# A change to a kernel

A Trainium2 kernel in raw Bass. Each change is traced through the code before it is run; then its result is given, and at the end why.

## The inputs

From the reference program:

~~~python
D_MODEL = 1024
BATCH = 1
SEQ = 512
DEPTH = 1
GDN_HEADS = 8
GDN_HEAD_DIM = 128
GDN_WIDTH = GDN_HEADS * GDN_HEAD_DIM
GDN_CHUNK = 64
CONV_K = 5
DIL_GROUPS = ((128, 1), (512, 4), (2048, 16))
DIL_N_GROUPS = 3
DIL_HEADS_PER_GROUP = 4
DIL_HEADS = DIL_N_GROUPS * DIL_HEADS_PER_GROUP
DIL_HEAD_DIM = 128
DIL_WIDTH = DIL_HEADS * DIL_HEAD_DIM
DIL_OUT_WIDTH = DIL_HEADS_PER_GROUP * DIL_HEAD_DIM
DIL_BLOCK = 64
REL_BUCKETS = 32
REL_MAX_DIST = 1024
D_FF = 4 * D_MODEL
EPS = 1e-6
NEG = -1e30
C_QA = 0
C_KA = C_QA + GDN_WIDTH
C_VA = C_KA + GDN_WIDTH
C_ZA = C_VA + GDN_WIDTH
C_AF = C_ZA + GDN_WIDTH
C_AB = C_AF + GDN_HEADS
C_BF = C_AB + GDN_HEADS
C_BB = C_BF + GDN_HEADS
C_QB = C_BB + GDN_HEADS
C_KB = C_QB + DIL_WIDTH
C_VB = C_KB + DIL_WIDTH
C_GA = C_VB + DIL_WIDTH
C_GB = C_GA + D_MODEL
IN_COLS = C_GB + D_MODEL
DEPTH_2 = 2
GRID_W = 64
ROPE_THETA = 10000.0
HEAD_DIM = 64
BLOCK = 128
WINDOW = 128
A_HEADS = 6
A_KV_HEADS = 2
B_HEADS = 6
B_KV_HEADS = 2
C_HEADS = 4
def setup_inputs(seed=0):
    out = dict(first_inputs(seed))
    for name, value in second_inputs(seed + 1).items():
        if name != "x":
            out[name + "_2"] = value
    return out
def setup_inputs(seed=0):
    import zlib
    import numpy as np
    out = dict(_drawn_inputs(seed))
    spreads = {}
    factors = {'norm_g_2': 8.0,
     'a_q_norm_2': 8.0,
     'a_k_norm_2': 8.0,
     'b_sink_2': 8.0,
     'c_q_norm_2': 8.0,
     'c_kv_norm_2': 8.0,
     'final_g_2': 2.668}
    for name, (base, spread) in spreads.items():
        noise = np.random.default_rng([zlib.crc32(name.encode()), seed]).standard_normal(out[name].shape)
        drawn = base * np.exp(spread * noise) if base else spread * noise
        out[name] = __import__('jax').numpy.asarray(drawn.astype(out[name].dtype))
    for name, factor in factors.items():
        out[name] = (out[name] * factor).astype(out[name].dtype)
    return out
~~~

## The kernel

This version passes the check below. Parts that the changes do not touch are left out, as marked.

~~~python
from contextlib import ExitStack
import math
import numpy as np
import concourse.bass as bass
from concourse import mybir
F32 = mybir.dt.float32
F32R = mybir.dt.float32r
ALU = mybir.AluOpType
ACT = mybir.ActivationFunctionType
AX = mybir.AxisListType.X
P = 128
S = 512
TT = S // P
D = 1024
KO = D // P
FF = 4 * D
EPS = 1e-6
# ... lines 18 to 22 left out
LAYERS = 2
RAW_SLOTS = 4
SPLIT_SLOTS = 3
SLOT = KO * 256
BANKS = 8
# ... lines 28 to 41 left out
    for half in range(2):
        out += [(f"GA{half}", KO, 512), (f"WA{half}", KO, 512), (f"GB{half}", KO, 512), (f"WB{half}", 4, 512)]
    out += [(f"WO{i}", KO, 512) for i in range(2)]
    for hf in range(2):
# ... lines 46 to 77 left out
    for at, rel, ok in ((0, o1, np.abs(o1) <= 64), (1024, o2 * 4, np.abs(o2) <= 64),
                        (1280, o2 * 4, (o2 % 4 == 0) & (np.abs(o2) <= 4 * 64))):
# ... lines 80 to 98 left out
    row, col = i[:, None], i[None, :]
    ident = np.eye(P, dtype=np.float32)
# ... lines 101 to 105 left out
        low = ((row // b) % 2 == 1) & (col // b == row // b - 1)
# ... lines 107 to 110 left out
    tabs = []
# ... lines 112 to 131 left out
def build(nc, xT, cols, base, gdnc, tabs, wgate, relb, sel, small, wts, out, scratch, old):
    subs = sub_list()
    offs = np.concatenate([[0], np.cumsum([P * k * n for _, _, k, n in subs])])
    table, banks, frees = {}, {}, {}
    known, old_banks, old_frees = old if old else ({}, {}, {})
    ctx = ExitStack()
    with ctx:
        def sb(name, shape):
            return ctx.enter_context(nc.sbuf_tensor(name, shape, F32))
        def sem(name):
            return ctx.enter_context(nc.semaphore(name))
        psum = [ctx.enter_context(nc.psum_tensor(f"bank{i}", [P, 512], F32)) for i in range(BANKS)]
# ... lines 144 to 149 stand in the diff
            def stage(self, s, barrier=True):
                i = STAGES.index(s)
                if i and self.who != "pool":
                    table[("end", STAGES[i - 1], self.who)] = (sems[STAGES[i - 1], self.who], self.n)
                self.sem, self.n = sems[s, self.who], 0
                for w in ("pe", "act", "dve"):
                    if i and barrier:
                        self.wait_ge(*at(("end", STAGES[i - 1], w)))
                if s == "zgate" and barrier:
                    self.wait_ge(*at(("end", "gdn", "pool")))
            def last(self):
                return self.sem, self.n
            def wait_ge(self, s, v):
                if v > self.seen.get(s.name, 0):
                    self.seen[s.name] = v
                    self.eng.wait_ge(s, v)
            def did(self, *labels, free=None):
                self.n += 1
                for l in labels:
                    assert l not in table, l
                    table[l] = (self.sem, self.n)
                if free:
                    frees.setdefault(free, []).append((self.sem, self.n))
                return self.sem, 1
        def at(label):
            if not known:
                return psum_sem, 0
            s, v = known[label]
            return byname[s], v
        byname = {s.name: s for s in sems.values()}
        psum_sem = sems["load", "pe"]
        XH = [ctx.enter_context(nc.sbuf_tensor(f"x_part{i}", [P, KO, S], F32R)) for i in range(2)]
# ... lines 182 to 185 left out
        BASE = sb("BASE", [P, 3 * P])
        COL = sb("COL", [P, NCOL])
        ident, ones, bones = (BASE[:, i * P:(i + 1) * P] for i in range(3))
        STAT = sb("STAT", [P, 8 * 64 + 1])
        def wk(at, *shape):
            n = int(np.prod(shape))
            v = WK[:, at:at + n]
            if len(shape) == 2:
                return v.rearrange("p (a b) -> p a b", b=shape[1])
            if len(shape) == 3:
                return v.rearrange("p (a b c) -> p a b c", b=shape[1], c=shape[2])
            return v
        def col(name, i=0, n=1):
            a = COLS[name][0] + i
            return COL[:, a:a + n]
        def parts(name, at, *shape):
            n = int(np.prod(shape))
            out = []
            for i in range(2):
                t = nc.alloc_sbuf_tensor_at(name=f"{name}{i}", shape=[P, *shape], dtype=F32R, offset=wk_base + 4 * (at + i * n))
                out.append(t)
            return out
        XT = wk(8192, KO, S)
# ... lines 209 to 240 left out
        out_done = sem("out_done")
# ... lines 242 to 256 left out
        def weights(chunk, c):
            i = next(i for i, (n, c0, k, m) in enumerate(subs) if n == chunk and c0 <= c < c0 + m)
            _, c0, k, n = subs[i]
            q["pe"].wait_ge(*at(("split", i)))
            return [w.rearrange("p (k n) -> p k n", n=n) for w in (high_part(i), low_part(i))], c - c0, i
        rounded = [0]
        def ahead(chunk=None, c=0, upto=None):
            act = q["act"]
            if upto is None:
                upto = next(i for i, (n, c0, k, m) in enumerate(subs) if n == chunk and c0 <= c < c0 + m) + SPLIT_SLOTS
                if upto < first_after_gdn + SPLIT_SLOTS:
                    upto = min(upto, first_after_gdn - 1)
            while rounded[0] <= min(upto, len(subs) - 1):
                i = rounded[0]
                if i >= SPLIT_SLOTS:
                    act.wait_ge(*at(("subfree", i - SPLIT_SLOTS)))
                act.wait_ge(*at(("w", i)))
                act.eng.activation(high_part(i), raw_part(i), ACT.Copy).then_inc(*act.did(("hi", i)))
                rounded[0] += 1
        def used(i):
            table[("subfree", i)] = q["pe"].last()
        block = ctx.enter_context(nc.Block())
        q = {}
        def job(name, pool=range(BANKS)):
            pe = q["pe"]
            turn = turns.get(tuple(pool), 0)
            turns[tuple(pool)] = turn + 1
            bank = pool[turn % len(pool)]
            for s, v in old_frees.get(tenant.get(bank), []):
                pe.wait_ge(byname[s], v)
            if known and bank in tenant:
                assert tenant[bank] in old_frees, ("never freed", tenant[bank])
            tenant[bank] = name
            banks[name] = bank
            return psum[bank]
        turns, tenant = {}, {}
        def ps(name):
            return psum[old_banks.get(name, 0)]
        def fm(name, chunk, c0, src, bank=None, start=True, stop=True, need=None):
            pe = q["pe"]
            W, c, i = weights(chunk, c0)
            b = bank if bank is not None else job(name)
            kn = len(src[0])
            for k in range(kn):
                if need:
                    pe.wait_ge(*at(need(k)))
                for n, (w, x) in enumerate(((0, 0), (0, 1), (1, 0))):
                    mm = pe.eng.matmul(b[:, :], W[w][:, k, c:c + P], src[x][k], start=start and k == 0 and n == 0,
                                       stop=stop and k == kn - 1 and n == 2)
            mm.then_inc(*pe.did(*([("pe", name)] if stop else [])))
            used(i)
        def tm(bank, lo, chunk, c0, n, src, labels=()):
            pe = q["pe"]
            W, c, i = weights(chunk, c0)
            for k in range(KO):
                for j, (w, x) in enumerate(((0, 0), (1, 0), (0, 1))):
                    mm = pe.eng.matmul(bank[:, lo:lo + n], src[x](k), W[w][:, k, c:c + n], start=k == 0 and j == 0,
                                       stop=k == KO - 1 and j == 2)
            mm.then_inc(*pe.did(*labels))
            used(i)
# ... lines 317 to 327 stand in the diff
            SQ = norm_mem(nm)[0]
            for k in range(n):
# ... lines 330 to 336 stand in the diff
                for done in need(k):
                    act.wait_ge(*done)
# ... lines 339 to 342 left out
            act.eng.activation(STAT[:, 512:513], col("one"), ACT.Ln).then_inc(*act.did())
            act.wait_ge(*at(("pe", nm)))
            act.eng.activation(RSB, ps(nm)[:, :], ACT.Ln, bias=col("eps"), scale=1.0 / D)\
# ... lines 346 to 356 stand in the diff
            def low(k):
# ... lines 358 to 372 stand in the diff
        GC_ = wk(12288, 18 * P)
        QF = wk(14592, HEADS, S)
        KF = wk(18688, HEADS, S)
        VTOK = wk(22784, TT, HEADS, P)
        KTOK = wk(26880, TT, HEADS, P)
        OTOK = wk(30976, TT, HEADS, P)
# ... lines 379 to 386 left out
        WGS = parts("w_gate_part", 19200, KO, 32)
        GF = wk(19712, S)
# ... lines 389 to 407 left out
        def gates_sum_pe():
# ... lines 409 to 412 left out
            for t in range(TT):
# ... lines 414 to 416 left out
                mm = pe.eng.matmul(b[:, 64 + t * 16:64 + t * 16 + 16], ones, Gg[:, t, :], start=True, stop=True)
            mm.then_inc(*pe.did(("pe", "gc")))
        def load_act():
            act = q["act"]
            act.stage("load")
            act.wait_ge(*at("const"))
            def arrived(k):
# ... lines 424 to 430 stand in the diff
            act.eng.activation(EA, col("a_log", 0, 16), ACT.Exp).then_inc(*act.did("ea"))
# ... lines 432 to 535 left out
                    act.eng.activation(RS2[:, i, :], ps(("ss", c, i))[:, :], ACT.Ln, bias=col("eps"))\
# ... lines 537 to 556 left out
                    act.eng.activation(SQ2[:, i, :], dst_tile(c, i), ACT.Square).then_inc(*act.did(("sq", c, i)))
# ... lines 558 to 615 left out
                    .then_inc(*dve.did(("scaled", c, i), *([("ktile", c, i)] if c >= 2 else [])))
        T_, U_, P_, A_, QM_ = range(5)
# ... lines 618 to 903 left out
        QB = wk(26880, 3, S)
        KB = wk(28416, 3, S)
        VB = wk(29952, TT, 3 * P)
        LG = wk(31488, 2, 768)
        PT = wk(33024, 2, 768)
        BI = wk(34560, 2, 768)
        BR = wk(12288, 1536)
        VF = wk(12288, 3, S)
# ... lines 912 to 1103 left out
                V.tensor_scalar(DST[:, n, 1:2], DST[:, n, 0:1], -1.0, None, ALU.mult).then_inc(*dve.did(("nm", n)))
            def scaled(n):
                dve.wait_ge(*at(("pr", n)))
                V.reciprocal(DRI[:, n:n + 1], DST[:, n, 2:3]).then_inc(*dve.did())
                dve.wait_ge(*dve.last())
                V.tensor_scalar(LG[:, n % 2, :], LG[:, n % 2, :], DRI[:, n:n + 1], None, ALU.mult).then_inc(*dve.did(("pn", n)))
# ... lines 1110 to 1162 left out
        def merge_dve():
# ... lines 1164 to 1166 left out
            for half in range(2):
# ... lines 1168 to 1172 left out
                for i in range(4):
# ... lines 1174 to 1177 left out
                    V.tensor_tensor(TM[:, i, :], TM[:, i, :], SG[:, i, :], ALU.add).then_inc(*dve.did(("mg", half, 1, i)))
                for i in range(4):
                    dve.wait_ge(*at(("mgh", half, i)))
# ... lines 1181 to 1230 stand in the diff
                    for i in range(4):
                        fm(("f2", hf, 4 * half + i), f"F2{hf}{half}{kb}", i * P, [[x[:, kb * KO + k, :] for k in range(KO)] for x in FT],
                           bank=bs[i], start=kb == 0, stop=kb == 1, need=lambda k: ("fl", hf, kb * KO + k))
        def ff_act(hf):
            act = q["act"]
            act.stage(f"ff{hf + 1}")
            for j in range(HF):
                act.wait_ge(*at(("relu", hf, j)))
                act.eng.activation(FT[0][:, j, :], RL[:, j % 4, :], ACT.Square).then_inc(*act.did(("fh", hf, j)))
                if j % 2:
# ... lines 1241 to 1248 stand in the diff
            dve.stage(f"ff{hf + 1}")
            def low(j):
                r = RL[:, j % 4, :]
                dve.wait_ge(*at(("fh", hf, j)))
                V.tensor_tensor(r, r, r, ALU.mult).then_inc(*dve.did())
                dve.wait_ge(*dve.last())
# ... lines 1255 to 1261 stand in the diff
            for k in range(KO):
# ... lines 1263 to 1283 stand in the diff
        UQ = SMALL[:, 0:768].rearrange("p (k n) -> p k n", k=2)
        UKV = SMALL[:, 768:1280]
        LST = wk(36864, 256)
        QKF = wk(15360, 8, S)
        CQ = wk(19456, 4, S)
        CK = wk(21504, 4, S)
# ... lines 1290 to 1295 stand in the diff
        LGP = SQL
        SC_A, SC_C = 64 ** -0.5, 96 ** -0.5
        def attention_heads():
# ... lines 1299 to 1305 left out
            for h in range(4):
                out.append((CQ[0:96, h, :], CK[0:96, h, :], 256 + 64 * h, 768 + 64 * h, SC_C, "C", h))
            return [out[i] for i in (12, 6, 0, 7, 1, 8, 2, 13, 9, 3, 10, 4, 14, 11, 5, 15)]
# ... lines 1309 to 1330 stand in the diff
                pe.wait_ge(*at((L, "qn", i)))
                b = job((L, "rot", i))
                E.matmul(b[:, :], tab("ra") if i < 4 else tab("rb"), QKF[:, i, :], start=True, stop=True).then_inc(*pe.did(("pe", (L, "rot", i))))
# ... lines 1334 to 1387 left out
            def av(n, t):
# ... lines 1389 to 1394 left out
                for j, k in enumerate(ks):
                    mm = E.matmul(ob[:, t * 64:(t + 1) * 64], PTB[:, t % 2, j * P:(j + 1) * P], VT2[:, k, vc:vc + 64], start=j == 0, stop=j == len(ks) - 1)
# ... lines 1397 to 1406 left out
            for j in range(KO):
                b = job((L, "mt", j))
                pe.wait_ge(*at((L, "otm")))
                for t in range(TT):
# ... lines 1411 to 1432 stand in the diff
                act.wait_ge(*at(("pe", (L, "ass", i))))
                A.activation(RSL[:, i, :], ps((L, "ass", i))[:, :], ACT.Ln, bias=col("eps"), scale=1.0 / 64).then_inc(*act.did(free=(L, "ass", i)))
# ... lines 1435 to 1455 stand in the diff
                act.wait_ge(*at((L, "anorm")))
                A.activation(RSL[:, i, :], ps((L, "css", i))[:, :], ACT.Ln, bias=col("eps"), scale=1.0 / m).then_inc(*act.did(free=(L, "css", i)))
            act.wait_ge(*act.last())
            for i in range(2):
# ... lines 1460 to 1466 stand in the diff
                A.activation(CQ[0:96, h, :], ps((L, "uq", h))[0:96, :], ACT.Copy).then_inc(*act.did((L, "cqc", h), free=(L, "uq", h)))
# ... lines 1468 to 1470 left out
            for t in range(TT):
                act.wait_ge(*at(("pe", (L, "uv", t))))
                A.activation(VT2[:, t, 256:512], ps((L, "uv", t))[:, 0:256], ACT.Copy).then_inc(*act.did(free=(L, "uv", t)))
            for g in range(2):
# ... lines 1475 to 1481 stand in the diff
            steps = len(heads) * TT
            for i in range(steps + 2):
                if i < steps:
# ... lines 1485 to 1492 left out
                    src = LGB[:, t, 0:w] if kind == "B" else ps((L, "l", n, t))[:, 0:w]
# ... lines 1494 to 1496 left out
                    if t == TT - 1 and kind == "B":
                        A.activation(LST[:, 32 + 4 * (n % 2):36 + 4 * (n % 2)], LST[:, 8 * (n % 2) + 4:8 * (n % 2) + 8], ACT.Exp,
                                     bias=col("sink", 6 * l + h)).then_inc(*act.did((L, "esink", n)))
                if i >= 2 and i % 2 == 0:
# ... lines 1501 to 1510 stand in the diff
                e.wait_ge(*at((L, "av", *((n, t - 2) if t >= 2 else (n - 1, t + 2)))))
            w = P * (4 if heads[n][5] != "B" else 2 if t in (0, 3) else 3)
            dst, src = PTB[:, t % 2, 0:w], ps((L, "pt", n, t))[:, 0:w]
            ins = e.eng.activation(dst, src, ACT.Copy) if e.who == "act" else e.eng.tensor_copy(dst, src)
            ins.then_inc(*e.did((L, "ptc", n, t), free=(L, "pt", n, t)))
        LGB = CL.rearrange("p a b -> p (a b)")[:, 0:12 * P].rearrange("p (a b) -> p a b", b=3 * P)
        def lay_dve(l):
# ... lines 1518 to 1526 stand in the diff
                g = col("aqn" if i < 3 else "akn", l)
# ... lines 1528 to 1533 stand in the diff
                V.tensor_tensor(dst[0:m], dst[0:m], c[0:m], ALU.mult).then_inc(*dve.did())
                dve.wait_ge(*dve.last())
                V.tensor_tensor(dst[0:m], dst[0:m], tmp[0:m], ALU.add).then_inc(*dve.did(*lab))
            for i in range(4):
                dve.wait_ge(*at(("pe", (L, "ass", i))))
# ... lines 1539 to 1544 stand in the diff
                g = col("cqn", 2 * l + i) if i < 2 else col("ckvn", l)
                V.scalar_tensor_tensor(out=CL[0:m, i, :], in0=CL[0:m, i, :], scalar=g[0:m], in1=RSL[0:m, i // 2, :], op0=ALU.mult, op1=ALU.mult)\
# ... lines 1547 to 1576 left out
                V.tensor_reduce(mx, src, AX, ALU.max).then_inc(*dve.did(**({} if kind == "B" else dict(free=(L, "l", n, t)))))
# ... lines 1578 to 1581 left out
                    V.tensor_scalar(nm, mx, -1.0, None, ALU.mult).then_inc(*dve.did((L, "nm", n, t)))
                else:
                    V.tensor_scalar(nm, mx, -sc, None, ALU.mult).then_inc(*dve.did((L, "nm", n, t)))
# ... lines 1585 to 1601 left out
            for i in range(steps + 6):
# ... lines 1603 to 1606 left out
                if i >= 5 and (i - 5) % TT == TT - 1:
# ... lines 1608 to 1620 stand in the diff
            eng.dma_start(COL[:, :], cols).then_inc(const_in, 16)
            for i in range(KO // 2):
                eng.dma_start(XT[:, 2 * i:2 * i + 2, :], xT.rearrange("(k p) s -> p k s", p=P)[:, 2 * i:2 * i + 2, :]).then_inc(x_in[i], 16)
# ... lines 1624 to 1626 left out
            for i, (_, _, k, n) in enumerate(subs):
# ... lines 1628 to 1632 left out
                src = wts[int(offs[i]):int(offs[i + 1])].rearrange("(p n) -> p n", p=P)
# ... lines 1634 to 1637 left out
        def _(eng):
# ... lines 1639 to 1647 left out
            ff_pe(1)
# ... lines 1649 to 1655 stand in the diff
            load_act()
# ... lines 1657 to 1663 left out
            ff_act(1)
# ... lines 1665 to 1674 stand in the diff
            load_dve()
# ... lines 1676 to 1682 left out
            ff_dve(1)
# ... lines 1684 to 1690 stand in the diff
            def low(i):
                pool.wait_ge(*at(("hi", i)))
                eng.tensor_tensor(low_part(i), raw_part(i), high_part(i).bitcast(F32), ALU.subtract).then_inc(w_split, 1)
            for i in range(first_after_gdn):
# ... lines 1695 to 1702 stand in the diff
              relb=(BUCKETS + 1, 12), sel=(BUCKETS + 1, 1536), small=(LAYERS, P, 1280))
def make_program(new):
    old = None
    for _ in range(2):
# ... lines 1707 to 1716 left out
    A = np.asarray
# ... lines 1718 to 1725 left out
    get = {}
# ... lines 1727 to 1735 left out
        for kb in range(4):
            get[f"F2{kb // 2}{i}{kb % 2}"] = w_ff2[kb * D:(kb + 1) * D, i * 512:(i + 1) * 512]
    for hh in range(4):
        for nm, c in (("q", C_QB), ("k", C_KB), ("v", C_VB)):
# ... lines 1740 to 1774 left out
    base, gdnc, tabs = shape_constants()
# ... lines 1776 to 1782 left out
    return dict(xT=np.ascontiguousarray(A(x)[0].T), cols=cols, base=base, gdnc=gdnc, tabs=tabs, wgate=tiled(w_in[:, C_AF:C_QB]).reshape(P, KO * 32),
                relb=np.concatenate([A(rel_bias), np.ones((1, 12), np.float32)], 0), sel=bias_selectors(), small=small, wts=wts)
# ... lines 1785 to 1791 left out
~~~

## The check

Each version is built for the chip and then run in the instruction-level simulator with its race detector on. The run must end, and the outputs must be finite and agree with the reference within bounds. A version can fail by a data race, a semaphore race, a deadlock, NaN or inf, wrong values, a read of memory that it has not written, or a refusal by the build. The simulator fills memory that was never written with NaN and refuses most reads of bytes that still belong to an earlier tile.

## Change 1, to the kernel above

~~~diff
--- before.py
+++ after.py
@@ -144,6 +144,7 @@
         STAGES = ["load", "qkv", "gdn", "zgate", "dil", "merge", "proj", "ff1", "ff2", "lay0", "lay1"]
         sems = {(s, e): sem(f"{s}_{e}_done") for s in STAGES for e in ("pe", "act", "dve")}
         sems["gdn", "pool"] = sem("gdn_pool_done")
+        sems["proj", "pool"] = sem("row_factors_done")
         class Queue:
             def __init__(self, eng, who):
                 self.eng, self.who, self.seen, self.n = eng, who, {}, 0
@@ -317,11 +318,8 @@
         HTS = [[x[:, k, :] for k in range(KO)] for x in XH]
         def tokens(t):
             return [lambda k, x=x: x[:, k, t * P:(t + 1) * P] for x in XH]
-        NORM_AT = dict(load=(14592, 16640, 17152), proj=(12288, 35072, 35584), ff2=(12288, 35072, 35584),
-                       lay=(12288, 14336, 29696), final=(12288, 14336, 29696))
         def norm_mem(nm):
-            a, b, c = NORM_AT[{"n1": "load", "npost": "proj", "nmlp": "proj", "npost2": "ff2", "nf": "final"}.get(nm, "lay")]
-            return wk(a, 4, S), wk(b, S), wk(c, 2, S)
+            return wk(14592, 4, S), wk(16640, S), wk(17152, 2, S)
         def pe_norm(nm, n=KO):
             pe = q["pe"]
             b = job(nm)
@@ -330,7 +328,7 @@
                 pe.wait_ge(*at((nm, "sq", k)))
                 pe.eng.matmul(b[:, :], ones, SQ[:, k % 4, :], start=k == 0, stop=k == n - 1)\
                     .then_inc(*pe.did((nm, "sqused", k), *([("pe", nm)] if k == n - 1 else [])))
-        def act_norm(nm, src, need=lambda k: (), n=KO, split=False, before_sum=lambda: None):
+        def act_norm(nm, src, need=lambda k: (), n=KO, before_sum=lambda: None):
             act = q["act"]
             SQ, RSB, _ = norm_mem(nm)
             for k in range(n):
@@ -346,11 +344,10 @@
                 .then_inc(*act.did(free=nm))
             act.wait_ge(*act.last())
             act.eng.activation(RSB, RSB, ACT.Exp, scale=-0.5).then_inc(*act.did((nm, "rs")))
-            if split:
-                for k in range(KO):
-                    act.wait_ge(*at((nm, "tmp", k)))
-                    act.eng.activation(XH[0][:, k, :], norm_mem(nm)[2][:, k % 2, :], ACT.Copy).then_inc(*act.did((nm, "hi", k)))
-        def dve_norm(nm, src, wcol, dst=None):
+            for k in range(KO):
+                act.wait_ge(*at((nm, "tmp", k)))
+                act.eng.activation(XH[0][:, k, :], norm_mem(nm)[2][:, k % 2, :], ACT.Copy).then_inc(*act.did((nm, "hi", k)))
+        def dve_norm(nm, src, wcol):
             dve = q["dve"]
             _, RSB, TMP = norm_mem(nm)
             dve.wait_ge(*at((nm, "rs")))
@@ -358,15 +355,117 @@
                 dve.wait_ge(*at((nm, "hi", k)))
                 dve.eng.tensor_tensor(XH[1][:, k, :], TMP[:, k % 2, :], XH[0][:, k, :].bitcast(F32), ALU.subtract).then_inc(*dve.did((nm, "h", k)))
             for k in range(KO):
-                if dst is None and k >= 2:
+                if k >= 2:
                     low(k - 2)
                     dve.wait_ge(*dve.last())
-                o = dst[:, k, :] if dst is not None else TMP[:, k % 2, :]
-                dve.eng.scalar_tensor_tensor(out=o, in0=src[:, k, :], scalar=col(wcol, k), in1=RSB,
+                dve.eng.scalar_tensor_tensor(out=TMP[:, k % 2, :], in0=src[:, k, :], scalar=col(wcol, k), in1=RSB,
                                              op0=ALU.mult, op1=ALU.mult).then_inc(*dve.did((nm, "tmp", k)))
-            if dst is None:
-                low(KO - 2)
-                low(KO - 1)
+            low(KO - 2)
+            low(KO - 1)
+        ROWS = {nm: STAT[:, 16 * i:16 * i + 16] for i, nm in enumerate(("npost", "nmlp", "npost2", "lay0", "lay1", "nf"))}
+        HALF = STAT[:, 120:124]
+        def squares(nm):
+            a = {"npost": 12288, "nmlp": 18688, "npost2": 12288, "lay0": 25600, "lay1": 25600, "nf": 12288}[nm]
+            return wk(a, 4 if nm in ("npost", "npost2", "nf") else KO, S)
+        def total(nm):
+            return wk(35072, S) if nm in ("npost", "npost2") else wk(14336, S) if nm == "nf" else squares(nm)[:, 0, :]
+        def act_square(nm, k, src):
+            act = q["act"]
+            SQ = squares(nm)
+            n = SQ.shape[1]
+            if k >= n:
+                act.wait_ge(*at((nm, "added", max(k - n, 1))))
+            act.eng.activation(SQ[:, k % n, :], src, ACT.Square, scale=D ** -0.5).then_inc(*act.did((nm, "sq", k)))
+        def dve_add(nm, k):
+            dve = q["dve"]
+            SQ, ACC = squares(nm), total(nm)
+            n = SQ.shape[1]
+            dve.wait_ge(*at((nm, "sq", k)))
+            if k == 1:
+                dve.wait_ge(*at((nm, "sq", 0)))
+            else:
+                dve.wait_ge(*at((nm, "added", k - 1)))
+            dve.eng.tensor_tensor(ACC, SQ[:, 0, :] if k == 1 else ACC, SQ[:, k % n, :], ALU.add).then_inc(*dve.did((nm, "added", k)))
+        def pe_rows(nm, last_apart):
+            pe = q["pe"]
+            b = job((nm, "rows"))
+            SQ = squares(nm)
+            terms = [(total(nm), (nm, "added", KO - 1 - last_apart))]
+            if last_apart:
+                terms.append((SQ[:, (KO - 1) % SQ.shape[1], :], (nm, "sq", KO - 1)))
+            for j, (x, ready) in enumerate(terms):
+                pe.wait_ge(*at(ready))
+                for t in range(TT):
+                    mm = pe.eng.matmul(b[:, 4 * j + t:4 * j + t + 1], x[:, t * P:(t + 1) * P], ones[:, 0:1], start=True, stop=True)
+                mm.then_inc(*pe.did(("pe", (nm, "sum", j))))
+        def dve_rows(nm, last_apart):
+            dve = q["dve"]
+            b = ps((nm, "rows"))
+            R = ROWS[nm]
+            dve.wait_ge(*at(("pe", (nm, "sum", int(last_apart)))))
+            if last_apart:
+                dve.eng.scalar_tensor_tensor(out=R[:, 0:4], in0=b[:, 0:4], scalar=EPS, in1=b[:, 4:8], op0=ALU.add, op1=ALU.add).then_inc(*dve.did((nm, "ss")))
+            else:
+                dve.eng.tensor_scalar(R[:, 0:4], b[:, 0:4], EPS, None, ALU.add).then_inc(*dve.did((nm, "ss")))
+        def pool_rows(nm):
+            pool = q["pool"]
+            pool.wait_ge(*at((nm, "ss")))
+            pool.eng.tensor_tensor(ROWS[nm][:, 8:12], ROWS[nm][:, 0:4], HALF, ALU.pow).then_inc(*pool.did((nm, "rows")))
+        def pe_spread(nm):
+            pe = q["pe"]
+            b = psum[banks[(nm, "rows")]]
+            pe.wait_ge(*at((nm, "rows")))
+            for t in range(TT):
+                mm = pe.eng.matmul(b[:, t * P:(t + 1) * P], ROWS[nm][:, 8 + t:9 + t].broadcast_to([P, P]), ident, start=True, stop=True)
+            mm.then_inc(*pe.did(("pe", (nm, "rs"))))
+        def act_spread(nm, dst):
+            act = q["act"]
+            act.wait_ge(*at(("pe", (nm, "rs"))))
+            act.eng.activation(dst, ps((nm, "rows"))[:, :], ACT.Copy).then_inc(*act.did((nm, "rs"), free=(nm, "rows")))
+        def late_high(nm, k, wcol, need):
+            act = q["act"]
+            act.wait_ge(*need)
+            act.eng.activation(XH[0][:, k, :], XT[:, k, :], ACT.Copy, scale=col(wcol, k)).then_inc(*act.did((nm, "hi", k)))
+        def late_low(nm, k, wcol):
+            dve = q["dve"]
+            dve.wait_ge(*at((nm, "hi", k)))
+            dve.eng.scalar_tensor_tensor(out=XH[1][:, k, :], in0=XT[:, k, :], scalar=col(wcol, k), in1=XH[0][:, k, :].bitcast(F32),
+                                         op0=ALU.mult, op1=ALU.subtract).then_inc(*dve.did((nm, "h", k)))
+        def residual_dve(nm, new, src, wcol, gain):
+            dve = q["dve"]
+            V = dve.eng
+            dve.wait_ge(*at(("pe", (nm, "rs"))))
+            RS = ps((nm, "rows"))[:, :]
+            for k in range(KO):
+                y = src[:, k, :]
+                if gain:
+                    op = V.scalar_tensor_tensor(out=y, in0=y, scalar=col(gain, k), in1=RS, op0=ALU.mult, op1=ALU.mult)
+                else:
+                    dve.wait_ge(*at((nm, "y", k)))
+                    op = V.tensor_tensor(y, y, RS, ALU.mult)
+                op.then_inc(*dve.did(free=(nm, "rows") if k == KO - 1 else None))
+                dve.wait_ge(*dve.last())
+                V.tensor_tensor(XT[:, k, :], XT[:, k, :], y, ALU.add).then_inc(*dve.did((nm, "x", k)))
+                if k:
+                    late_low(new, k - 1, wcol)
+            late_low(new, KO - 1, wcol)
+            for k in range(1, KO):
+                dve_add(new, k)
+        def fm4(names, chunk, src, need):
+            pe = q["pe"]
+            halves = [weights(chunk, c) for c in (0, 256)]
+            bs = [job(n) for n in names]
+            for k in range(len(src[0])):
+                pe.wait_ge(*at(need(k)))
+                for j, b in enumerate(bs):
+                    W, c, _ = halves[j // 2]
+                    c = j % 2 * P
+                    for n, (w, x) in enumerate(((0, 0), (0, 1), (1, 0))):
+                        mm = pe.eng.matmul(b[:, :], W[w][:, k, c:c + P], src[x][k], start=k == 0 and n == 0,
+                                           stop=k == len(src[0]) - 1 and n == 2)
+            mm.then_inc(*pe.did(*[("pe", n) for n in names]))
+            for _, _, i in halves:
+                used(i)
         GT = wk(18432, TT, 32)
         WRKG = [[wk(g * 2560 + i * 512, 4, P) for i in range(5)] for g in range(4)]
         ST = wk(10240, 4, 4, P)
@@ -424,7 +523,7 @@
                 if k == 6:
                     ahead(upto=0)
                 return [(x_in[k // 2], 16)]
-            act_norm("n1", XT, need=arrived, split=True, before_sum=lambda: ahead(upto=1))
+            act_norm("n1", XT, need=arrived, before_sum=lambda: ahead(upto=1))
         def gates_act():
             act = q["act"]
             a, e1, l1 = SM[0], SM[1], SM[2]
@@ -1181,50 +1280,55 @@
                     V.tensor_tensor(MG[1][:, 4 * half + i, :], TM[:, i, :], MG[0][:, 4 * half + i, :].bitcast(F32), ALU.subtract)\
                         .then_inc(*dve.did(("mgl", 4 * half + i)))
         Y = wk(14592, KO, S)
-        def res_act(nm, jobs):
-            act = q["act"]
-            def copy(k):
-                act.wait_ge(*at(("pe", jobs[k])))
-                act.eng.activation(Y[:, k, :], ps(jobs[k])[:, :], ACT.Copy).then_inc(*act.did((nm, "y", k), free=jobs[k]))
-                if k % 2:
-                    ahead(f"WO{k // 4}", (k - 1) % 4 * P)
-                return [act.last()]
-            act_norm(nm, Y, need=copy)
-        def res_dve(nm, wcol):
-            dve = q["dve"]
-            V = dve.eng
-            RSB = norm_mem(nm)[1]
-            dve.wait_ge(*at((nm, "rs")))
-            for k in range(KO):
-                V.scalar_tensor_tensor(out=Y[:, k, :], in0=Y[:, k, :], scalar=col(wcol, k), in1=RSB, op0=ALU.mult, op1=ALU.mult).then_inc(*dve.did())
-                dve.wait_ge(*dve.last())
-                V.tensor_tensor(XT[:, k, :], XT[:, k, :], Y[:, k, :], ALU.add).then_inc(*dve.did((nm, "x", k)))
         def proj_pe():
             pe = q["pe"]
             pe.stage("proj", barrier=False)
             for i in range(KO):
                 fm(("wo", i), f"WO{i // 4}", i % 4 * P, [[x[:, k, :] for k in range(KO)] for x in MG],
                    need=lambda k: ("mgl", k))
-            pe_norm("npost")
-            pe_norm("nmlp")
+            pe_rows("npost", True)
+            pe_spread("npost")
         def proj_act():
-            q["act"].stage("proj")
-            res_act("npost", [("wo", k) for k in range(KO)])
-            act_norm("nmlp", XT, need=lambda k: [at(("npost", "x", k))], split=True)
+            act = q["act"]
+            act.stage("proj")
+            for k in range(KO):
+                act.wait_ge(*at(("pe", ("wo", k))))
+                act_square("npost", k, ps(("wo", k))[:, :])
+                act.eng.activation(Y[:, k, :], ps(("wo", k))[:, :], ACT.Copy, scale=col("ln_mix_post", k))\
+                    .then_inc(*act.did(("npost", "y", k), free=("wo", k)))
+                if k % 2 and k < KO - 1:
+                    ahead(f"WO{k // 4}", (k - 1) % 4 * P)
+            for k in range(KO):
+                late_high("nmlp", k, "ln_mlp_pre", at(("npost", "x", k)))
+                act_square("nmlp", k, XT[:, k, :])
+            ahead("WO1", 2 * P)
+            act_spread("nmlp", RSM)
         def proj_dve():
-            q["dve"].stage("proj")
-            q["dve"].wait_ge(*at("x1"))
-            res_dve("npost", "ln_mix_post")
-            dve_norm("nmlp", XT, "ln_mlp_pre")
+            dve = q["dve"]
+            dve.stage("proj")
+            dve.wait_ge(*at("x1"))
+            for k in range(1, KO - 1):
+                dve_add("npost", k)
+            dve_rows("npost", True)
+            residual_dve("npost", "nmlp", Y, "ln_mlp_pre", None)
+            dve_rows("nmlp", False)
         HF = FF // P // 2
         FT = parts("f_part", 14592, HF, S)
         RL = wk(12288, 4, S)
         Y2 = wk(30976, KO, S)
+        RSM = wk(35584, S)
         def ff_pe(hf):
             pe = q["pe"]
             pe.stage(f"ff{hf + 1}", barrier=False)
+            if hf == 0:
+                fm4([("f1", 0, j) for j in range(4)], "F10", HTS, lambda k: ("nmlp", "h", k))
             for j in range(HF):
-                fm(("f1", hf, j), f"F1{(hf * HF + j) // 4}", j % 4 * P, HTS, need=lambda k: ("nmlp", "h", k))
+                if hf or j >= 4:
+                    fm(("f1", hf, j), f"F1{(hf * HF + j) // 4}", j % 4 * P, HTS)
+                if hf == 0 and j == 4:
+                    pe_rows("nmlp", False)
+                if hf == 0 and j == 5:
+                    pe_spread("nmlp")
             for half in range(2):
                 bs = [job(("f2", hf, 4 * half + i)) for i in range(4)]
                 for kb in range(2):
@@ -1241,8 +1345,16 @@
                     ahead(f"F1{(hf * HF + j) // 4}", (j - 1) % 4 * P)
             for half in range(2):
                 for kb in range(2):
-                    ahead(f"F2{hf}{half}{kb}", 0)
-                    ahead(f"F2{hf}{half}{kb}", 256)
+                    if hf and kb:
+                        for i in range(4):
+                            k = 4 * half + i
+                            act.wait_ge(*at(("y2", k)))
+                            act_square("npost2", k, Y2[:, k, :])
+                            if i % 2 and k < KO - 1:
+                                ahead(f"F2{hf}{half}{kb}", i // 2 * 256)
+                    else:
+                        ahead(f"F2{hf}{half}{kb}", 0)
+                        ahead(f"F2{hf}{half}{kb}", 256)
         def ff_dve(hf):
             dve = q["dve"]
             V = dve.eng
@@ -1255,7 +1367,9 @@
                 V.tensor_tensor(FT[1][:, j, :], r, FT[0][:, j, :].bitcast(F32), ALU.subtract).then_inc(*dve.did(("fl", hf, j)))
             for j in range(HF):
                 dve.wait_ge(*at(("pe", ("f1", hf, j))))
-                V.tensor_scalar(RL[:, j % 4, :], ps(("f1", hf, j))[:, :], 0.0, None, ALU.max).then_inc(*dve.did(("relu", hf, j), free=("f1", hf, j)))
+                dve.wait_ge(*at(("nmlp", "rs")))
+                V.scalar_tensor_tensor(out=RL[:, j % 4, :], in0=ps(("f1", hf, j))[:, :], scalar=0.0, in1=RSM,
+                                       op0=ALU.max, op1=ALU.mult).then_inc(*dve.did(("relu", hf, j), free=("f1", hf, j)))
                 if j:
                     low(j - 1)
             low(HF - 1)
@@ -1263,21 +1377,21 @@
                 dve.wait_ge(*at(("pe", ("f2", hf, k))))
                 if hf:
                     V.tensor_tensor(Y2[:, k, :], ps(("f2", hf, k))[:, :], Y2[:, k, :], ALU.add).then_inc(*dve.did(("y2", k), free=("f2", hf, k)))
+                    if 2 <= k:
+                        dve_add("npost2", k - 1)
                 else:
                     V.tensor_copy(Y2[:, k, :], ps(("f2", hf, k))[:, :]).then_inc(*dve.did(free=("f2", hf, k)))
         def ffn_pe():
-            pe_norm("npost2")
+            pe_rows("npost2", True)
+            pe_spread("npost2")
         def ffn_act():
-            act_norm("npost2", Y2, need=lambda k: [at(("y2", k))])
+            for k in range(KO):
+                late_high("lay0", k, "norm_g0", at(("npost2", "x", k)))
+                act_square("lay0", k, XT[:, k, :])
+            ahead("F2111", 256)
         def ffn_dve():
-            dve = q["dve"]
-            V = dve.eng
-            RSB = norm_mem("npost2")[1]
-            dve.wait_ge(*at(("npost2", "rs")))
-            for k in range(KO):
-                V.scalar_tensor_tensor(out=Y2[:, k, :], in0=Y2[:, k, :], scalar=col("ln_mlp_post", k), in1=RSB, op0=ALU.mult, op1=ALU.mult).then_inc(*dve.did())
-                dve.wait_ge(*dve.last())
-                V.tensor_tensor(XT[:, k, :], XT[:, k, :], Y2[:, k, :], ALU.add).then_inc(*dve.did(("residual", 0, k)))
+            dve_rows("npost2", True)
+            residual_dve("npost2", "lay0", Y2, "norm_g0", "ln_mlp_post")
         TABS = wk(31744, NTAB)
         tab = lambda n: TABS[:, TAB[n][0]:TAB[n][0] + TAB[n][1]]
         SMALL = wk(35584, 2 * 384 + 512)
@@ -1290,6 +1404,8 @@
         VT2 = wk(23552, TT, 512)
         GTM = wk(25600, TT, D)
         OTM = GTM
+        MIX = parts("mix_part", 15360, KO, S)
+        RSB = wk(14336, S)
         CL = wk(29696, 4, S)
         SQL = wk(12288, 4, S)
         RSL = CQ
@@ -1309,22 +1425,32 @@
         heads = attention_heads()
         LOGIT_BANKS, TURN_BANKS, OUT_BANKS = (0, 1, 2, 3), (4, 5), (6, 7)
         PTB = wk(14336, 2, S)
-        def residual(l):
-            return lambda k: [at(("residual", l, k))]
         def lay_pe(l):
             pe = q["pe"]
             E = pe.eng
             L = f"lay{l}"
-            pe_norm((L, "n"))
             pe.stage(L, barrier=False)
-            for nm in "AB":
+            if l:
                 for i in range(4):
-                    fm((L, nm, i), f"L{l}{nm}", i * P, HTS, need=lambda k: ((L, "n"), "h", k))
-                if nm == "A":
-                    for i in range(4):
-                        pe.wait_ge(*at((L, "asq", i)))
-                        b = job((L, "ass", i))
-                        E.matmul(b[:, :], bones, SQL[:, i, :], start=True, stop=True).then_inc(*pe.did(("pe", (L, "ass", i))))
+                    fm((L, "A", i), f"L{l}A", i * P, HTS, need=lambda k: (L, "h", k))
+                    if i == 1:
+                        pe_rows(L, False)
+                    if i == 2:
+                        pe_spread(L)
+                fm((L, "B", 0), f"L{l}B", 0, HTS)
+                fm((L, "B", 1), f"L{l}B", P, HTS)
+            else:
+                fm4([(L, "A", i) for i in range(4)], f"L{l}A", HTS, lambda k: (L, "h", k))
+                fm((L, "B", 0), f"L{l}B", 0, HTS)
+                pe_rows(L, False)
+                fm((L, "B", 1), f"L{l}B", P, HTS)
+                pe_spread(L)
+            fm((L, "B", 2), f"L{l}B", 2 * P, HTS)
+            for i in range(4):
+                pe.wait_ge(*at((L, "asq", i)))
+                b = job((L, "ass", i))
+                E.matmul(b[:, :], bones, SQL[:, i, :], start=True, stop=True).then_inc(*pe.did(("pe", (L, "ass", i))))
+            fm((L, "B", 3), f"L{l}B", 3 * P, HTS)
             pe.wait_ge(*at("tabs"))
             pe.wait_ge(*at(("small", l)))
             for i in range(8):
@@ -1411,22 +1537,19 @@
                     mm = E.transpose(b[:, t * P:(t + 1) * P], OTM[:, t, j * P:(j + 1) * P], ident)
                 mm.then_inc(*pe.did(("pe", (L, "mt", j))))
             for i in range(KO):
-                fm((L, "O", i), f"L{l}O{i // 4}", i % 4 * P, HTS, need=lambda k: (L, "mix", k))
+                fm((L, "O", i), f"L{l}O{i // 4}", i % 4 * P, [[x[:, k, :] for k in range(KO)] for x in MIX], need=lambda k: (L, "mix", k))
         def lay_act(l):
             act = q["act"]
             A = act.eng
             L = f"lay{l}"
-            act_norm((L, "n"), XT, need=residual(l), split=True)
             act.stage(L)
             if l == 0:
                 act.eng.dma_start(TABS, tabs).then_inc(tabs_in, 16)
             act.eng.dma_start(SMALL, small[l]).then_inc(small_in[l], 16)
+            act_spread(L, RSB)
             for i in range(4):
-                act.wait_ge(*at(("pe", (L, "A", i))))
-                act.wait_ge(*at(("pe", (L, "n"))))
-                A.activation(SQL[:, i, :], ps((L, "A", i))[:, :], ACT.Square).then_inc(*act.did((L, "asq", i)))
-                act.wait_ge(*act.last())
-                A.activation(QKF[:, i, :], ps((L, "A", i))[:, :], ACT.Copy).then_inc(*act.did((L, "ac", i), free=(L, "A", i)))
+                act.wait_ge(*at((L, "ac", i)))
+                A.activation(SQL[:, i, :], QKF[:, i, :], ACT.Square).then_inc(*act.did((L, "asq", i)))
                 if i % 2:
                     ahead(f"L{l}A", (i - 1) * P)
             for i in range(4):
@@ -1435,21 +1558,14 @@
             act.wait_ge(*act.last())
             for i in range(4):
                 A.activation(RSL[:, i, :], RSL[:, i, :], ACT.Exp, scale=-0.5).then_inc(*act.did((L, "ars", i)))
-            for i in range(4):
-                act.wait_ge(*at(("pe", (L, "B", i))))
-                A.activation(QKF[:, 4 + i, :], ps((L, "B", i))[:, :], ACT.Copy).then_inc(*act.did((L, "qn", 4 + i), free=(L, "B", i)))
-                if i % 2:
-                    ahead(f"L{l}B", (i - 1) * P)
+            ahead(f"L{l}B", 0)
+            ahead(f"L{l}B", 2 * P)
             for i, m in enumerate((P, 64, P)):
-                act.wait_ge(*at(("pe", (L, "C", i))))
                 act.wait_ge(*at((L, "ropes")))
-                A.activation(SQL[0:m, i, :], ps((L, "C", i))[0:m, :], ACT.Square).then_inc(*act.did((L, "csq", i)))
-                act.wait_ge(*act.last())
-                A.activation(CL[0:m, i, :], ps((L, "C", i))[0:m, :], ACT.Copy).then_inc(*act.did((L, "ccp", i), free=(L, "C", i)))
+                act.wait_ge(*at((L, "ccp", i)))
+                A.activation(SQL[0:m, i, :], CL[0:m, i, :], ACT.Square).then_inc(*act.did((L, "csq", i)))
                 if i == 1:
                     ahead(f"L{l}C", 0)
-            act.wait_ge(*at(("pe", (L, "C", 3))))
-            A.activation(CL[0:96, 3, :], ps((L, "C", 3))[0:96, :], ACT.Copy).then_inc(*act.did((L, "krc"), free=(L, "C", 3)))
             ahead(f"L{l}C", 256)
             for i, m in enumerate((192, 128)):
                 act.wait_ge(*at(("pe", (L, "css", i))))
@@ -1460,7 +1576,7 @@
                 A.activation(RSL[:, i, :], RSL[:, i, :], ACT.Exp, scale=-0.5).then_inc(*act.did((L, "crs", i)))
             for t in range(TT):
                 act.wait_ge(*at(("pe", (L, "V", t))))
-                A.activation(VT2[:, t, 0:256], ps((L, "V", t))[:, 0:256], ACT.Copy).then_inc(*act.did(free=(L, "V", t)))
+                A.activation(VT2[:, t, 0:256], ps((L, "V", t))[:, 0:256], ACT.Copy, scale=ROWS[L][:, 8 + t:9 + t]).then_inc(*act.did(free=(L, "V", t)))
             ahead(f"L{l}V", 0)
             for h in range(4):
                 act.wait_ge(*at(("pe", (L, "uq", h))))
@@ -1475,7 +1591,7 @@
                 ahead(f"L{l}G{g}", 0)
                 for t in range(TT):
                     act.wait_ge(*at(("pe", (L, "G", g, t))))
-                    A.activation(GTM[:, t, g * 512:(g + 1) * 512], ps((L, "G", g, t))[:, :], ACT.Silu).then_inc(*act.did(free=(L, "G", g, t)))
+                    A.activation(GTM[:, t, g * 512:(g + 1) * 512], ps((L, "G", g, t))[:, :], ACT.Silu, scale=ROWS[L][:, 8 + t:9 + t]).then_inc(*act.did(free=(L, "G", g, t)))
                 ahead(f"L{l}G{g}", 256)
             A.activation(LST[:, 192:204], col("sink", 0, 12), ACT.Copy).then_inc(*act.did((L, "ready_act")))
             act.wait_ge(*at((L, "ready")))
@@ -1501,10 +1617,18 @@
                     ptcopy(act, L, *divmod(i - 2, TT))
             for j in range(KO):
                 act.wait_ge(*at(("pe", (L, "mt", j))))
-                A.activation(XH[0][:, j, :], ps((L, "mt", j))[:, :], ACT.Copy).then_inc(*act.did((L, "mixh", j)))
-            for g in range(2):
-                for c in (0, 256):
-                    ahead(f"L{l}O{g}", c)
+                A.activation(MIX[0][:, j, :], ps((L, "mt", j))[:, :], ACT.Copy).then_inc(*act.did((L, "mixh", j)))
+            nl = f"lay{l + 1}" if l < LAYERS - 1 else "nf"
+            for k in range(KO):
+                if l < LAYERS - 1:
+                    late_high(nl, k, f"norm_g{l + 1}", at(("residual", l + 1, k)))
+                else:
+                    act.wait_ge(*at(("residual", l + 1, k)))
+                act_square(nl, k, XT[:, k, :])
+                if l == LAYERS - 1 and 4 <= k < 7:
+                    A.activation(OUT[:, k, :], XT[:, k, :], ACT.Copy, scale=col("final_g", k)).then_inc(*act.did(("outg", k)))
+                if k % 2:
+                    ahead(f"L{l}O{k // 4}", (k - 1) % 4 * P)
         def ptcopy(e, L, n, t):
             e.wait_ge(*at(("pe", (L, "pt", n, t))))
             if t >= 2 or n:
@@ -1518,9 +1642,17 @@
             dve = q["dve"]
             V = dve.eng
             L = f"lay{l}"
-            dve_norm((L, "n"), XT, f"norm_g{l}")
+            if l == 0:
+                dve_rows(L, False)
             dve.stage(L)
-            dve.wait_ge(*at("tabs"))
+            dve.wait_ge(*at((L, "rs")))
+            def scaled(dst, nm, m, *labels):
+                dve.wait_ge(*at(("pe", nm)))
+                V.tensor_tensor(dst[0:m], ps(nm)[0:m, :], RSB[0:m], ALU.mult).then_inc(*dve.did(*labels, free=nm))
+            for i in range(4):
+                scaled(QKF[:, i, :], (L, "A", i), P, (L, "ac", i))
+            for i in range(2):
+                scaled(QKF[:, 4 + i, :], (L, "B", i), P, (L, "qn", 4 + i))
             for i in range(4):
                 dve.wait_ge(*at((L, "ac", i)))
                 dve.wait_ge(*at((L, "ars", i)))
@@ -1528,6 +1660,9 @@
                 V.scalar_tensor_tensor(out=QKF[:, i, :], in0=QKF[:, i, :], scalar=g, in1=RSL[:, i, :], op0=ALU.mult, op1=ALU.mult)\
                     .then_inc(*dve.did((L, "qn", i)))
             table[(L, "anorm")] = (dve.sem, dve.n)
+            for i in range(2, 4):
+                scaled(QKF[:, 4 + i, :], (L, "B", i), P, (L, "qn", 4 + i))
+            dve.wait_ge(*at("tabs"))
             def rope(dst, rot, c, s, tmp, m, rel, lab):
                 dve.wait_ge(*at(("pe", rot)))
                 V.tensor_tensor(tmp[0:m], ps(rot)[0:m, :], s[0:m], ALU.mult).then_inc(*dve.did(free=rot))
@@ -1539,6 +1674,8 @@
             for i in range(8):
                 rope(QKF[:, i, :], (L, "rot", i), tab("ac" if i < 4 else "bc"), tab("asn" if i < 4 else "bs"), SQL[:, i % 4, :], P, None,
                      [(L, "ropes")] if i == 7 else [])
+            for i, m in enumerate((P, 64, P, 96)):
+                scaled(CL[:, i, :], (L, "C", i), m, (L, "krc") if i == 3 else (L, "ccp", i))
             for i, m in enumerate((P, 64, P)):
                 dve.wait_ge(*at((L, "ccp", i)))
                 dve.wait_ge(*at((L, "crs", i // 2)))
@@ -1608,13 +1745,25 @@
                     finish((i - 5) // TT)
             for j in range(KO):
                 dve.wait_ge(*at((L, "mixh", j)))
-                V.tensor_tensor(XH[1][:, j, :], ps((L, "mt", j))[:, :], XH[0][:, j, :].bitcast(F32), ALU.subtract)\
+                V.tensor_tensor(MIX[1][:, j, :], ps((L, "mt", j))[:, :], MIX[0][:, j, :].bitcast(F32), ALU.subtract)\
                     .then_inc(*dve.did((L, "mix", j), free=(L, "mt", j)))
+            nl = f"lay{l + 1}" if l < LAYERS - 1 else "nf"
             for k in range(KO):
                 dve.wait_ge(*at(("pe", (L, "O", k))))
                 V.tensor_tensor(XT[:, k, :], ps((L, "O", k))[:, :], XT[:, k, :], ALU.add)\
                     .then_inc(*dve.did(("residual", l + 1, k), free=(L, "O", k)))
-        OUT = wk(15360, KO, S)
+                if k and l < LAYERS - 1:
+                    late_low(nl, k - 1, f"norm_g{l + 1}")
+                if k > 1:
+                    dve_add(nl, k - 1)
+            if l < LAYERS - 1:
+                late_low(nl, KO - 1, f"norm_g{l + 1}")
+                dve_add(nl, KO - 1)
+                dve_rows(nl, False)
+            else:
+                dve_rows(nl, True)
+        OUT = wk(25600, KO, S)
+        RSF = wk(14848, S)
         @block.sync
         def _(eng):
             sp = Queue(eng, "sp")
@@ -1649,7 +1798,8 @@
             ffn_pe()
             lay_pe(0)
             lay_pe(1)
-            pe_norm("nf")
+            pe_rows("nf", True)
+            pe_spread("nf")
         @block.scalar
         def _(eng):
             q["act"] = act = Queue(eng, "act")
@@ -1665,10 +1815,11 @@
             ffn_act()
             lay_act(0)
             lay_act(1)
-            act_norm("nf", XT, need=residual(LAYERS))
-            act.wait_ge(*at(("nf", "tmp", KO - 1)))
-            eng.dma_start(out.rearrange("(k p) s -> p k s", p=P), OUT).then_inc(out_done, 16)
-            eng.wait_ge(out_done, 16)
+            act_spread("nf", RSF)
+            for k in (0, 1, 4, 2, 5, 3, 7, 6):
+                act.wait_ge(*at(("out", k)))
+                eng.dma_start(out.rearrange("(k p) s -> p k s", p=P)[:, k, :], OUT[:, k, :]).then_inc(out_done, 16)
+            eng.wait_ge(out_done, 16 * KO)
         @block.vector
         def _(eng):
             q["dve"] = Queue(eng, "dve")
@@ -1684,7 +1835,11 @@
             ffn_dve()
             lay_dve(0)
             lay_dve(1)
-            dve_norm("nf", XT, "final_g", OUT)
+            dve = q["dve"]
+            dve.wait_ge(*at(("pe", ("nf", "rs"))))
+            for k in (0, 1, 2, 3, 7):
+                eng.scalar_tensor_tensor(out=OUT[:, k, :], in0=XT[:, k, :], scalar=col("final_g", k), in1=ps(("nf", "rows"))[:, :],
+                                         op0=ALU.mult, op1=ALU.mult).then_inc(*dve.did(("out", k)))
         @block.gpsimd
         def _(eng):
             q["pool"] = pool = Queue(eng, "pool")
@@ -1695,8 +1850,19 @@
                 low(i)
             gdn_pool(low)
             table["end", "gdn", "pool"] = pool.last()
+            pool.stage("proj", barrier=False)
+            eng.memset(HALF, -0.5).then_inc(*pool.did())
+            pool.wait_ge(*pool.last())
+            rows_before = {("F11", 0): "npost", ("F11", 256): "nmlp", ("L0B", 0): "npost2", ("L0B", 256): "lay0", ("L1B", 0): "lay1"}
             for i in range(first_after_gdn + 2, len(subs)):
+                if subs[i][:2] in rows_before:
+                    pool_rows(rows_before[subs[i][:2]])
                 low(i)
+            pool_rows("nf")
+            pool.wait_ge(*at(("nf", "rs")))
+            for k in (4, 5, 6):
+                pool.wait_ge(*at(("outg", k)))
+                eng.tensor_tensor(OUT[:, k, :], OUT[:, k, :], RSF, ALU.mult).then_inc(*pool.did(("out", k)))
     names = lambda t: {k: (s.name, v) for k, (s, v) in t.items()}
     return names(table), banks, {k: [(s.name, v) for s, v in x] for k, x in frees.items()}
 SHAPES = dict(xT=(D, S), cols=(P, NCOL), base=(P, 3 * P), gdnc=(P, 18 * P), tabs=(P, NTAB), wgate=(P, KO * 32),
~~~

### Trace

1. The hunks in order.
 - `sems["proj","pool"]` is a new semaphore.
 - `norm_mem` is reduced to the load addresses; `act_norm` and `dve_norm` lose their variants.
 - New helpers: `ROWS`/`HALF` in STAT, `squares`, `total`, `pe_rows`, `dve_rows`, `pool_rows`, `pe_spread`, `act_spread`, `late_high`/`late_low`, `residual_dve`, `fm4`.
 - proj uses them; ff applies the row factor through RSM and squares Y2 during F2.
 - lay0/lay1 apply it after the matmul (RSB, or `scale=ROWS`), and the mix moves from XH to MIX.
 - The final norm is split over DVE and Pool, with eight output DMAs.
 - Pool interleaves `pool_rows` with the weight splits.

2. Arithmetic. `act_square` gives x²/1024, and `ones[:, 0:1]` as the moving operand gives one sum per token on 128 partitions. EPS is added, and Pool raises the sum to HALF = -0.5. `ROWS[...].broadcast_to([P, P])` against ident gives out[m, n] = r[n], which is the factor along the free axis in every partition. In ff, max(x,0)·r equals relu(x·r) because r > 0. V and G are token-major and take the per-partition `scale=`. The uq and uv products come from normalised latents and need no factor. The algebra holds.

3. Ring of squares. npost has four slots at 12288..14336. k=4 and k=5 wait for added 1, k=6 for added 2, k=7 for added 3, so slots 0..3 have each been consumed. The separate last term is slot 3, guarded by sq 7. For KO slots there is no reuse. `ACC` updates wait for the previous add's count. No slot is overwritten early.

4. Are regions reused too soon?
 - nmlp squares at 18688..22784 overlap FT[0] from j=8. `("fh",0,8)` waits for relu 8, which waits for `("nmlp","rs")`, and that follows the PE sum of those squares.
 - npost2 squares overlap RL; square 0 waits for y2 0, issued after the last `low` on DVE.
 - RSM at 35584 overlaps SMALL; the SMALL load follows the lay0 barrier, after every ff2 DVE read.
 - lay squares at 25600..29696 overlap OTM; they wait for residuals, which follow all transposes on PE.
 - MIX at 15360..23552 covers QKF, CQ and CK and stops exactly at VT2. Its first write waits for `mt`, after all heads.
 - RSB at 14336 shares PTB slot 0, whose PE readers precede lay1's spread.
 These close.

5. Does proj wait in a circle? Act at k=5 calls `ahead("WO1",0)`, reaching F10/256; Pool splits it, then does `pool_rows("npost")` before F11/0. PE sums after sq 7, DVE writes ss, Pool raises, PE spreads, and DVE emits x. Act ends with `ahead("WO1", 2*P)`, reaching F11/0. PE runs fm4 on F10, j=4, the sum, j=5 (still F11/0), then the spread. Pool does the nmlp rows before F11/256, and PE needs F11/256 only at j=6. Act rounds it at `ahead("F10",0)` after relu 1, hence after rs. No cycle.

6. ff2: at k=5 the ahead reaches L0A/256, and `ahead("F2111",256)` reaches L0B/0. `dve_rows("lay0")` stands before `dve.stage`, so the act barrier includes lay0's ss. That needs PE through fm4 L0A and B 0, with weights up to L0B/0, all rounded before the act barrier. Pool does npost2 rows before L0B/0 and lay0 rows before L0B/256. PE needs L0B/256 only after the spread. For lay1, A 0 and A 1 use L1A/0, A 2 uses L1A/256, and Pool does the rows before L1B/0. lay0's last `ahead` reaches L1B/0. The barriers can all be met.

7. Banks. After wo0..7 the npost rows take wo0's bank. f1 0..3, f1 4, nmlp rows and f1 5 take the next seven, each already freed by act. f1 6 returns to the npost rows bank, freed by DVE at k=7. In lay0 seven jobs precede the spread's completion; the banks of A and B among them are freed by `scaled`, the rows bank by `act_spread`. The reuse of the rows bank by `pe_spread` is ordered through ss and Pool after the DVE read.

8. Legality. Pool touches only STAT and OUT/RSF in SBUF. `dve_rows` with `last_apart` reads `in0=b[:, 0:4]` and `in1=b[:, 4:8]`, both PSUM. The Trainium skill's PSUM page says VectorE may take one PSUM tensor input, and that the chip reads a second as zeros without an error. On silicon one eighth of the sum of squares would be dropped in npost, npost2 and nf. The printed check promises no such model, and the skill names no builder refusal, so this stays a real hazard with unknown effect here.

9. HALF. The memset at STAT 120:124 is issued after gdn. The DST and DRI placements are left out, so an overlap cannot be shown. Pool waits for its own memset before the first pow.

10. Final norm. `act_spread("nf", RSF)` and the DVE products both wait only for `("pe", ("nf","rs"))` and read the same bank. The PSUM page counts read against read as a collision on the chip. No bytes are written by either read, so an ordinary data race rule sees no conflict; a strict bank rule would. Elsewhere (`mixh` before `mix`) act and DVE take turns. OUT slots 4..6 are written by act, waited for by Pool, multiplied by RSF after `rs`, then sent after `("out", k)`. Slots 0..3 and 7 come from DVE. Eight DMAs give 128 = 16·KO.

11. XH: its last PE readers in a layer precede the O matmuls, and `late_high` of the next norm waits for residual k. XT is read by `late_low` and the squares, and its next update lies behind later matmuls that need those results. In `residual_dve`, Y2 is overwritten only after the PE sum that waits for sq 7, so act has finished reading it.

12. Weighing. Ordering, slots, banks and arithmetic close. Two hardware hazards remain, the doubled PSUM input and the shared bank read, and neither is shown to be policed by this check. The riskiest new access in the ordinary sense is the FT[0] overlap with nmlp squares, closed by `dve.wait_ge(*at(("nmlp", "rs")))`. A pass is forecast, with real doubt from steps 8 and 10.

Verdict before the run: it passes the check (chance of passing: 60 in 100).

### Result

The version was refused by the build.

~~~text
AssertionError: scalar_tensor_tensor: in0 and in1 cannot both be in PSUM; an instruction reads at most one non-scalar input from PSUM (copy one to SBUF first)
  line 1823, in build: @block.vector
  line 1832, in _: proj_dve()
  line 1312, in proj_dve: dve_rows("npost", True)
  line 407, in dve_rows: dve.eng.scalar_tensor_tensor(out=R[:, 0:4], in0=b[:, 0:4], scalar=EPS, in1=b[:, 4:8], op0=ALU.add, op1=ALU.add).then_inc(*dve.did((nm, "ss")))
~~~

## Trying a fix

Step 8 found this fault but left the build's answer open. The message refuses `in0=b[:, 0:4]` with `in1=b[:, 4:8]`, reached first from `dve_rows("npost", True)`; npost2 and nf share the line. One partial sum can pass through SBUF, and unused `R[:, 4:8]` can hold it.

~~~diff
--- before.py
+++ after.py
@@ -405,5 +405,7 @@
             dve.wait_ge(*at(("pe", (nm, "sum", int(last_apart)))))
             if last_apart:
-                dve.eng.scalar_tensor_tensor(out=R[:, 0:4], in0=b[:, 0:4], scalar=EPS, in1=b[:, 4:8], op0=ALU.add, op1=ALU.add).then_inc(*dve.did((nm, "ss")))
+                dve.eng.tensor_scalar(R[:, 4:8], b[:, 0:4], EPS, None, ALU.add).then_inc(*dve.did())
+                dve.wait_ge(*dve.last())
+                dve.eng.tensor_tensor(R[:, 0:4], b[:, 4:8], R[:, 4:8], ALU.add).then_inc(*dve.did((nm, "ss")))
             else:
                 dve.eng.tensor_scalar(R[:, 0:4], b[:, 0:4], EPS, None, ALU.add).then_inc(*dve.did((nm, "ss")))
~~~

Each instruction now has one PSUM input, and the wait between them orders the write of `R[:, 4:8]` before its read. The sum and the label `ss` stay the same. The extra `did()` moves later counts, which the second build pass takes up. The ROWS slices stay below HALF at column 120. What could still show is a fault hidden so far: the shared nf bank read of step 10, or an overlap of HALF with left-out STAT users. A pass is likelier. Chance of passing: 80 in 100.

The patched version failed with a data race.

~~~text
PsumBankConflict: PSUM bank conflict (core 0): Activation READ(bank7) and the earlier DVE READ(bank7) both use PSUM bank 7, partitions 0-31, and nothing orders them: the earlier instruction is DVE instruction #1805 and engine Activation is only synchronized with DVE instructions through #1800. Two engines may not access one 2048-byte PSUM bank within the same 32-partition quadrant at the same time, reads included and whether or not their bytes overlap (here partitions 0-127 on DVE and 0-127 on Activation): the bank is one single-ported RAM per partition and the hardware does not arbitrate. On trn2 the NEFF runs to completion and NRT reports TRAINIUM_NC_ERROR_TYPE_PSUM_COLLISION (NRT_EXEC_COMPLETED_WITH_ERR, code 1004), a colliding read can return corrupted data and a colliding Activation or DVE write is mostly dropped; measured for every pairing of a PE write, an Activation read or write and a DVE read or write in one block, clean across quadrants and across banks. Order the two with a semaphore wait, or put them on different banks. (neuron-cc's scheduler fences such pairs, in a pass
~~~

### A second try, on top of the first

The first fault is gone: the build accepts the rewritten `dve_rows`. A second fault that it hid now shows, the one step 10 weighed as not policed. The message names a READ of bank 7 by Activation and an earlier one by DVE, #1805, with synchronization only through #1800. That gap fits the five products for `k in (0, 1, 2, 3, 7)`, likely #1801 to #1805, after the last `dve_rows`. Both those products and `act_spread("nf", RSF)` wait only for `("pe", ("nf", "rs"))`, then read the `("nf", "rows")` bank unordered. The change's new final products on DVE set it off. A repair can order the two readers. Waiting on `("nf", "rs")`, which `act_spread` signals, does so in one line and still covers the PE spread.

~~~diff
--- before.py
+++ after.py
@@ -1839,5 +1839,5 @@
             lay_dve(1)
             dve = q["dve"]
-            dve.wait_ge(*at(("pe", ("nf", "rs"))))
+            dve.wait_ge(*at(("nf", "rs")))
             for k in (0, 1, 2, 3, 7):
                 eng.scalar_tensor_tensor(out=OUT[:, k, :], in0=XT[:, k, :], scalar=col("final_g", k), in1=ps(("nf", "rows"))[:, :],
~~~

DVE now starts its five products only after the Activation copy out of the bank has completed, and that copy itself waits for the PE spread. No circle arises: `act_spread` needs nothing from those products, and act waits for `("out", k)` only later. The semaphore counts do not change. The conflict stood at the end of the program, so few accesses remain behind it; wrong values, for instance from HALF in STAT, stay possible. A pass is likely. Chance of passing: 89 in 100.

The patched version passed the check.

The pass confirms both parts together: one PSUM input per instruction in `dve_rows`, and one reader at a time on the nf bank. It also bears out that try 2 found the right pair of readers, since only the nf wait changed between the runs; the numbers #1801 to #1805 stay inferred. That `R[:, 4:8]` and `HALF` are clear of the other users of `STAT` rests on left-out lines, and only the pass speaks for it. The patch cures both faults for the check; it was not run on a chip. It gives up the overlap of the `RSF` copy with the five DVE products.

## Why change 1 failed

Two rules decide. A VectorE instruction may take at most one tensor input from PSUM, as the Trainium skill's PSUM page and the builder agree; the immediate EPS does not count. And two engines may not use one bank in the same quadrant unordered, reads included. Before the change neither could arise here: `pe_norm` accumulated one sum per norm, ACT alone read that bank, and DVE took `RSB` from SBUF.

On a chip. The build refuses this version, so no program exists and nothing reaches a chip.

The trace in hindsight. Step 8 went wrong. It had the operands and the right rule, then set them aside because "The printed check promises no such model". The check does list a refusal by the build, and an operand limit is the kind of rule that a build can apply. The code showed the fault before any run: `b` comes from `psum`, and `True` is passed for npost. The other new DVE instructions with two tensor inputs take at most one from PSUM, such as `in1=RS` beside `in0=y`.

Step 10 found the second fault. It set the skill's bank rule against "an ordinary data race rule" and left open which one the check applies; it did not weigh the fault as not policed, as try 2 says. The first try's run settled that: the check polices a bank by engine and quadrant, with reads included. Step 12 then forecast a pass on the ground that neither hazard was shown to be policed.

To carry over. When a change adds a VectorE instruction with two tensor inputs, trace each one to its memory. If both lie in PSUM, in one tensor or in two, and neither is a `[P, 1]` scalar operand or an input of the match pairs that the PSUM page exempts, forecast a build refusal, because the one-input limit is an operand rule and needs no unlucky schedule. Then look for two engines that use one bank in the same quadrant with nothing to order them, for instance because both wait only for the same label: reads collide too, so order the two, for instance with a wait of one for the other, or put them in different banks or quadrants.
